# Two-layer network: attention, gated recurrence, pooling attention, feed-forwards, RMS norms

A Trainium2 kernel in raw Bass, and a series of changes to it. Each change is traced through the code, then its result is given.

The kernel streams 167 weight pieces through four `raw` buffers; the scalar engine copies each into a high part `w_hi`, the vector engine subtracts to get the low part `w_lo`, and the tensor engine multiplies with both. The stages run in sequence: relative-bias attention, a feed-forward, a gated recurrence, two more feed-forwards, a mixture of rotary attention and pooling, and a last feed-forward, with RMS norms between them. Each engine has its own instruction queue, and most scratch values share one SBUF tensor `work`, carved up by `at(kib, ...)`. Order between queues comes only from counting semaphores: `landed` for arrived weights, `hi_done` and `lo_done` for split pieces, `used` for consumed ones, and many smaller ones per stage. `sync` refills a `raw` buffer for piece n once `lo_done` has reached `n - RAW + 1`.

## The inputs

The reference program's inputs, by name, type and shape:

~~~text
x: float32 [1, 256, 1024]
norm_mix: float32 [2, 1024]
norm_mlp: float32 [2, 1024]
attn_w_qkv: float32 [1, 1024, 3072]
attn_w_o: float32 [1, 1024, 1024]
attn_rel_bias: float32 [1, 16, 257]
rec_w_in: float32 [1, 1024, 2048]
rec_b_in: float32 [1, 2048]
rec_conv_w: float32 [1, 4, 1024]
rec_conv_b: float32 [1, 1024]
rec_w_ga: float32 [1, 8, 128, 128]
rec_b_ga: float32 [1, 8, 128]
rec_w_gx: float32 [1, 8, 128, 128]
rec_b_gx: float32 [1, 8, 128]
rec_a_param: float32 [1, 1024]
rec_w_o: float32 [1, 1024, 1024]
rec_b_o: float32 [1, 1024]
mlp_w1: float32 [2, 1024, 4096]
mlp_w2: float32 [2, 4096, 1024]
norm_final: float32 [1024]
ffn1_norm_2: float32 [1, 1024]
ffn1_w_gate_2: float32 [1, 1024, 2816]
ffn1_w_up_2: float32 [1, 1024, 2816]
ffn1_w_down_2: float32 [1, 2816, 1024]
mix_norm_2: float32 [1, 1024]
w_in_2: float32 [1, 1024, 1280]
sink_logits_2: float32 [1, 8]
pool_w_2: float32 [1, 4, 128, 128]
pool_scale_2: float32 [1, 512]
w_out_2: float32 [1, 1024, 1024]
ffn2_norm_2: float32 [1, 1024]
ffn2_w_gate_2: float32 [1, 1024, 2816]
ffn2_w_up_2: float32 [1, 1024, 2816]
ffn2_w_down_2: float32 [1, 2816, 1024]
final_norm_2: float32 [1024]
~~~

## The kernel

This version passes the check below. Parts that the changes do not touch are left out, as marked.

~~~python
from dataclasses import dataclass, field
import numpy as np
import concourse.bass as bass
from concourse import mybir
F32 = mybir.dt.float32
F32R = mybir.dt.float32r
BF16 = mybir.dt.bfloat16
ACT = mybir.ActivationFunctionType
ALU = mybir.AluOpType
P = 128
S = 256
T = S // P
D = 1024
KB = D // P
EPS = 1e-6
HD = 64
QSCALE = HD ** -0.5
N_HEADS, CHUNK, MAX_REL = 16, 64, 128
CONV = 4
D_FF, D_FF_2 = 4096, 2816
HEADS_2, KV_2, WINDOW, ROT, THETA = 8, 2, 128, 16, 500000.0
POOL_WINDOWS = (2, 4, 8, 16)
PG = len(POOL_WINDOWS)
BAND0 = P - max(POOL_WINDOWS) // 2
BAND1 = P + max(POOL_WINDOWS) // 2
NEG = -1e30
ER, FAR = 384, 2 * MAX_REL
TERMS = 9
PIECE = 2048
RING = 4
RAW = 4
LOOK = RING - 1
HALVED = 4
WARM = 40
HALF = D // 2
VECTORS = [("norm_mix0", 8), ("norm_mlp0", 8), ("norm_mix1", 8), ("norm_mlp1", 8), ("norm_final", 8),
           ("ffn1_norm", 8), ("mix_norm", 8), ("ffn2_norm", 8), ("b_in", 16), ("conv_b", 8), ("b_ga", 8),
           ("b_gx", 8), ("a_param", 8), ("conv_w", 8 * CONV), ("pool_scale", PG)]
L0, M0, L1, M1, F1, X2, F2 = range(7)
SPREAD = {j: i + 1 for i, j in enumerate((L0, L1, F1, X2, F2))}
SCALED = {L1: 1, F1: 2, X2: 3}
@dataclass
class Ffn:
# ... lines 44 to 49 left out
    def each(self):
        return self.nu + 1
    @property
    def bufs(self):
        return 3 if self.nu == 1 else 2
    def sums(self, p, i):
        return (self.g0 if self.nu == 1 else 2 * self.g0 - G_NU2) + self.nu * p + i + 1
    def banks(self, p, i):
        b = 4 + 2 * (p % 2 if self.nu == 1 else i)
        return b, b + 1
    def ups(self, p):
        return self.n0 if p == 0 else self.n0 + self.each * p - 1
    def down(self, p):
        return self.n0 + self.each * (p + 2) - 2 if p < self.pairs - 1 else self.n0 + self.each * self.pairs - 1
N_V, N_QK, N_WO = 0, 4, 12
FM0 = Ffn(M0, 16, 1, 16, 0)
N_REC, N_RO = 48, 56
FM1 = Ffn(M1, 60, 1, 16, 16)
FF1 = Ffn(F1, 92, 2, 11, 32)
N_MIX, N_OUT = 125, 130
FF2 = Ffn(F2, 134, 2, 11, 43)
TOTAL = 167
G_NU2 = 32
def bcast(ap, *dims):
    return bass.AP(tensor=ap.tensor, offset=ap.offset, ap=[list(ap.ap[0])] + [list(d) for d in dims])
def pair(ap):
    return ap.rearrange("p (b s) -> p b s", b=2)
def r32(ap):
    return ap.bitcast(F32)
def build(nc, A, out):
    def sb(name, shape, dt=F32):
        return nc.alloc_sbuf_tensor(name, shape, dt)[tuple(slice(None) for _ in shape)]
# ... lines 82 to 109 left out
    work = nc.alloc_sbuf_tensor("work", [P, work_bytes // 4], F32)
    bank = [nc.alloc_psum_tensor(f"bank{i}", [P, 512], F32)[:, :] for i in range(8)]
    acc = [[bank[0], bank[1]], [bank[2], bank[3]]]
    def at(kib, *shape):
        n, o = int(np.prod(shape)), int(kib * 256)
        assert (o + n) * 4 <= work_bytes, (kib, shape)
        v = work[:, o:o + n]
        if len(shape) == 1:
            return v
        names = "abcd"[:len(shape)]
        return v.rearrange(f"p ({' '.join(names)}) -> p {' '.join(names)}", **dict(zip(names, shape)))
    col_at, c = {}, 0
    for name, n in VECTORS:
        col_at[name], c = c, c + n
    def col(name, k):
        return cols[:, col_at[name] + k:col_at[name] + k + 1]
    def vec(name, i=0):
        return cols[:, col_at[name] + i * KB:col_at[name] + (i + 1) * KB]
    sem = nc.alloc_semaphore
    landed = [sem(f"landed{i}") for i in range(RAW)]
    hi_done, lo_done, used = sem("hi_done"), sem("lo_done"), sem("used")
    landed_first = [None] + [sem(f"landed_first{i}") for i in range(1, HALVED)]
    hi_first, lo_first = sem("hi_first"), sem("lo_first")
    x_in, h_in = [sem(f"x_in{i}") for i in range(4)], sem("h_in")
    landed_quarter, hi_quarter, lo_quarter = [sem(f"landed_quarter{i}") for i in range(3)], sem("hi_quarter"), \
        sem("lo_quarter")
    in_bias = [sem(f"in_bias{i}") for i in range(2)]
    in_cols, in_gate_a, in_gate_x, in_pool_w, in_sink, in_b_o, in_norm_final, in_norm_last, \
        in_rope, in_mask2, in_pool_m = (sem(f"in_{n}") for n in (
            "cols", "gate_a", "gate_x", "pool_w", "sink", "b_o", "norm_final", "norm_last", "rope",
            "mask2", "pool_m"))
    out_done = sem("out_done")
    consts = sem("consts")
    acc_done, h_added, ss_done = sem("acc_done"), sem("h_added"), sem("ss_done")
# ... lines 144 to 164 left out
    last_h, last_ss, last_var, last_root, last_r, last_hn, last_left, last_right = (sem(n) for n in (
        "last_h", "last_ss", "last_var", "last_root", "last_r", "last_hn", "last_left", "last_right"))
    def u_src(w, c):
        return w.rearrange("(k p) c -> p k c", p=P)[:, :, c:c + 2 * P]
    def d_src(w, r):
        return w[r:r + 2 * P, :].rearrange("(k p) c -> p k c", p=P)
    def ffn_pieces(ups, down, pairs):
        order = [u_src(w, 0) for w in ups]
        for p in range(1, pairs):
            order += [u_src(w, p * 2 * P) for w in ups]
            order.append(d_src(down, (p - 1) * 2 * P))
        return order + [d_src(down, (pairs - 1) * 2 * P)]
    def pool_src(i):
        return A["w_in2"][i * 4 * P:(i + 1) * 4 * P, 768:1280].rearrange("(k p) c -> p k c", p=P)
    def q_src(i):
        both = A["w_in2"].rearrange("(k p) c -> p k c", p=P)
        return [both[:, :, (2 * n + i) * P:(2 * n + i + 1) * P] for n in range(KV_2)]
    def heads_src(i, n):
        o = (n * 4 + 2 * i) * HD
        return A["w_out"][o:o + P, :].rearrange("(b p) c -> p b c", p=HD)
    pieces = [d_src(A["w_qkv"][:, 2 * D:3 * D], i * 2 * P) for i in range(4)]
    pieces += [u_src(A["w_qkv"], m % 2 * D + m // 2 * 2 * P) for m in range(8)]
    pieces += [d_src(A["w_o"], i * 2 * P) for i in range(4)]
    pieces += ffn_pieces([A["w1"][0]], A["w2"][0], FM0.pairs)
    pieces += [u_src(A["w_in"], m * 2 * P) for m in range(8)]
    pieces += [d_src(A["rec_w_o"], i * 2 * P) for i in range(4)]
    pieces += ffn_pieces([A["w1"][1]], A["w2"][1], FM1.pairs)
    pieces += ffn_pieces([A["f1_gate"], A["f1_up"]], A["f1_down"], FF1.pairs)
    pieces += [u_src(A["w_in2"], 512), q_src(0), pool_src(0), pool_src(1), q_src(1)]
    pieces += [d_src(A["w_out"], (2 + i) * 2 * P) for i in range(2)]
    pieces += [[heads_src(i, n) for n in range(KV_2)] for i in range(2)]
    pieces += ffn_pieces([A["f2_gate"], A["f2_up"]], A["f2_down"], FF2.pairs)
    assert len(pieces) == TOTAL
    def by_channel(n, to, here, *more):
        if n in (N_MIX + 1, N_MIX + 4):
            here = here.rearrange("p (n k c) -> p k n c", n=2, c=HD)
            to, *more = (x.rearrange("p (k n c) -> p k n c", n=2, c=HD) for x in (to, *more))
        return to, here, *more
    BY_HEAD = (N_MIX + 1, N_MIX + 4, N_OUT + 2, N_OUT + 3)
    x_home = at(32, KB + KB * S)
    gain_first, x_raw = x_home[:, 0:KB], x_home[:, KB:].rearrange("p (k s) -> p k s", k=KB)
    X_ENDS = [0, KB + S, KB + 2 * S, KB + 4 * S, KB + KB * S]
    junk, junk_first = at(0, 2 * T, HALF), at(24, 2 * T, HALF)
    turn_banks = [[bank[i] for i in {X2: (6, 7, 4, 5)}.get(j, (6, 7, 0, 2))] for j in range(7)]
    MIX_BANK = {0: 0, 1: 2, 4: 0}
    spread_bank = {L0: bank[7], L1: bank[7], F1: bank[1], X2: bank[7], F2: bank[1]}
    a_ = vec("a_param")
    spp, spn, gg = extra[:, 0:KB], extra[:, KB:2 * KB], extra[:, 2 * KB:3 * KB]
    conv_bias = extra[:, 3 * KB:]
    gains = [gain_first, vec("norm_mlp0"), vec("norm_mix1"), vec("norm_mlp1"), gg, vec("mix_norm"),
             vec("ffn2_norm")]
    tmp, low = [at(0, 2 * S), at(2, 2 * S), at(4, 2 * S)], at(12, 2 * S)
    sp = [at(46.5 + i / 16, KB) for i in range(6)]
    qT, kT, bias = at(24, KB, S), at(32, KB, S), at(8, N_HEADS, S)
    BP = S + CONV - 1
    xb, xc, rr, nt = at(4, KB, BP), at(13, KB, S), at(21, KB, S), at(29, KB, S)
    ig, sq = [at(37, 2, S), at(45, 2, S)], [at(39, 2, S), at(41, 2, S)]
    def blocks(x, p):
        return x[:, 2 * p:2 * p + 2, :]
    def rec_home(p):
        if p < 3:
            return pair(z_hi[:, p, :]), pair(z_lo[:, p, :])
        return blocks(xT_hi, p), blocks(xT_lo, p)
    bo_raw, bo_low = at(24, D), at(28, D)
    nf = at(8, D)
    q2, k2, v2 = at(24, 4, S), at(28, S), vbuf[:, :, 0:P]
    cs_t, mask2 = at(18, 2, S), at(32, T, S)
    pcT, dT, pool_m = at(4, T, 4 * P), at(8, PG, S), at(36, T, PG, S)
    kv = at(12, 2 * S)
    pc_bank, d_bank, y_bank = [bank[1], bank[3]], [bank[1], bank[3]], [bank[2], bank[1]]
    qf, tq = at(14, 2 * S), at(16, 2 * S)
    LANES = [*range(ROT // 2, ROT), *range(ROT // 2), *range(ROT, 32)]
# ... lines 237 to 250 left out
        def values(self, j, hd):
            n = hd if self.sinks else 2 * j + hd
            return slice(n * HD, (n + 1) * HD)
        def key(self, j):
            return self.k if self.sinks else self.k[:, j, :]
        def is_split(self, j):
            return j + 2 if self.sinks else 2 * j + 2
        def turn_bank(self, j, hd):
            return bank[0 if not self.sinks and hd and j < 5 else 7]
        def pp(self, j, hd):
            return self.homes[-1 if j == self.pairs - 1 else 0][hd]
        def cut(self, t):
            return slice(self.off[t], self.off[t] + self.widths[t])
    a1 = Heads("a1", KB, [P, S], qT, kT, vbuf, lambda j, hd, t: bias[:, 2 * j + hd, 0:[P, S][t]][:, ::-1],
               [at(3, 384), at(4.5, 384)], [[at(0, 384), at(1.5, 384)]], False)
    a2 = Heads("a2", HEADS_2 // 2, [S, S], q2, k2, v2, lambda j, hd, t: mask2[:, t, :],
               [at(34, 2 * S), at(44, 2 * S)],
               [[at(0, 2 * S), at(2, 2 * S)], [at(4, 2 * S), at(6, 2 * S)]], True)
    def qk_bank(m):
        return bank[4 + m] if m < 3 else bank[1 + m % 3]
    def qk_home(a, j):
        return [(zz[:, j % 2, 0:S], zz[:, 0 if a.sinks else j % 2, S:2 * S]) for zz in (z_hi, z_lo)]
    def o_home(slot):
        if slot == 0:
            return pair(z_hi[:, 2, :]), pair(z_lo[:, 2, :])
        here = slice(2 * slot, 2 * slot + 2)
        return xT_hi[:, here, :], xT_lo[:, here, :]
    def rms_pair():
        return bcast(rms, [0, 2], [1, S])
    def two(ap):
        return bcast(ap, [0, 2], [1, S])
    def row_bcast(a, n, rows=P):
        return bass.AP(tensor=a.tensor, offset=a.offset, ap=[[0, rows], [1, n]])
    def x_part(e, i):
        here = slice(X_ENDS[i], X_ENDS[i + 1])
        e.dma_start(x_home[:, here], A["x_turned"][:, here]).then_inc(x_in[i], 16)
    def first_quarter(e, i):
        k, here = i // 2, slice(i % 2 * HALF, (i % 2 + 1) * HALF)
        to, part = raw[0].rearrange("p (k c) -> p k c", k=2), pieces[0][:, k, here]
        e.dma_start(to[:, k, here], part).then_inc(landed_quarter[i] if i < 3 else landed[0], 16)
    def sync(e):
        def bias_part(i):
            heads = slice(i * N_HEADS // 2, (i + 1) * N_HEADS // 2)
            rows = bass.AP(tensor=A["er"].tensor, offset=A["er"].offset + heads.start * ER,
                           ap=[[1, P], [ER, N_HEADS // 2], [1, S]])
            e.dma_start(bias[:, heads, :], rows).then_inc(in_bias[i], 16)
        x_part(e, 0)
        for n, src in enumerate(pieces):
            if n >= RAW:
                e.wait_ge(lo_done, n - RAW + 1)
            if n in BY_HEAD:
                for i, part in enumerate(src):
                    if n < N_OUT:
                        here = raw[n % RAW].rearrange("p (n k c) -> p n k c", n=2, k=KB)[:, i, :, :]
                    else:
                        here = raw[n % RAW][i * HD:(i + 1) * HD, :].rearrange("p (k c) -> p k c", k=2)
                    e.dma_start(here, part).then_inc(landed[n % RAW], 16)
                continue
            dst = raw[n % RAW].rearrange("p (k c) -> p k c", k=src.shape[1])
            if n == 0:
                first_quarter(e, 1)
                first_quarter(e, 3)
                x_part(e, 2)
            elif n < HALVED:
                e.dma_start(dst[:, 0, :], src[:, 0, :]).then_inc(landed_first[n], 16)
                e.dma_start(dst[:, 1, :], src[:, 1, :]).then_inc(landed[n], 16)
                if n == 1:
                    x_part(e, 3)
            else:
                e.dma_start(dst, src).then_inc(landed[n % RAW], 16)
                if n == N_QK + 1:
                    e.dma_start(h, A["x"].rearrange("(t p) c -> p t c", p=P)).then_inc(h_in, 16)
                elif n == N_QK + 3:
                    bias_part(0)
                elif n == N_QK + 5:
                    bias_part(1)
        right = slice(HALF, D)
        for t in range(T):
            e.wait_ge(last_right, t + 1)
            e.dma_start(out[t * P:(t + 1) * P, right], res[:, t, right]).then_inc(out_done, 16)
        e.wait_ge(out_done, 64)
        e.nop()
    def scalar(e):
        def hi(n):
            e.wait_ge(landed[n % RAW], 16 * (n // RAW + 1 + sum(m <= n and (n - m) % RAW == 0 for m in BY_HEAD)))
            if n >= RING:
                e.wait_ge(used, n - RING + 1)
            e.activation(*by_channel(n, w_hi[n % RING], raw[n % RAW]), ACT.Copy).then_inc(hi_done, 1)
        def hi_part(n, kk):
            here = slice(kk * D, (kk + 1) * D)
            e.wait_ge(landed[n] if kk else landed_first[n], 16)
            e.activation(w_hi[n][:, here], raw[n][:, here], ACT.Copy).then_inc(hi_done if kk else hi_first, 1)
        def hi_quarter_of(half):
            here = slice(half * HALF, (half + 1) * HALF)
            e.wait_ge(landed_quarter[half] if half < 3 else landed[0], 16)
            e.activation(w_hi[0][:, here], raw[0][:, here], ACT.Copy).then_inc(hi_quarter if half < 3 else hi_done, 1)
        def x_hi(j, k):
            if j:
                e.wait_ge(turned, KB * (j - 1) + k + 1)
            else:
                e.wait_ge(x_in[2 if k < 4 else 3], 16)
            e.activation(xT_hi[:, k, :], turn_banks[j][k % 4][:, 0:S] if j else x_raw[:, k, :], ACT.Copy,
                         scale=gains[j][:, k:k + 1]).then_inc(xhi_done, 1)
        def square(j, half, t):
            if j:
                e.wait_ge(h_added, 4 * (j - 1) + 2 * half + t + 1)
            else:
                e.wait_ge(h_in, 16)
            i = 2 * half + t
            e.activation((junk if j else junk_first)[:, i, :], h[:, t, half * HALF:(half + 1) * HALF], ACT.Square,
                         accum_out=ssq[:, i:i + 1]).then_inc(ss_done, 1)
        def turn(j, later):
# ... lines 363 to 390 left out
        def normed_squares():
            for t in range(T):
                e.wait_ge(hn_done, t + 1)
                e.activation(at(16 + 4 * t, D), h[:, t, :], ACT.Square, accum_out=ssq2[:, t:t + 1]).then_inc(hn_ss, 1)
        def feed_forward(f, beside=None):
            if f.nu == 2:
                low_leaves(f, 0, 0)
# ... lines 398 to 421 left out
        def split_qk(a, j):
            if j >= 2:
                e.wait_ge(a.s, 2 * j - 2)
            q_hi, k_hi = qk_home(a, j)[0]
            e.activation(q_hi, a.q[:, j, :], ACT.Copy).then_inc(a.qkhi, 1)
            if not a.sinks:
                e.activation(k_hi, a.key(j), ACT.Copy).then_inc(a.qkhi, 1)
# ... lines 429 to 457 left out
                    p_ = a.pp(j, hd)[:, a.cut(t)]
                    ex = e.activation(p_, p_, ACT.Exp, bias=nm[:, c:c + 1], accum_out=sm[:, c:c + 1])
                ex.then_inc(a.ex, 1)
                scale_weights(a, j, hd)
        def split_o(a, m):
            e.wait_ge(a.oo, 2 * m + 2)
            if m == 1:
                e.wait_ge(used, N_QK + 8)
            e.activation(o_home(m)[0], blocks(a.q, m), ACT.Copy).then_inc(mix_hi, 1)
        first_quarter(e, 0)
        x_part(e, 1)
        first_quarter(e, 2)
        e.wait_ge(consts, 4)
        e.activation(tiny[:, 0, 0:1], ones[:, 0:1], ACT.Copy)
        hi_quarter_of(0)
        hi_quarter_of(1)
        hi_quarter_of(2)
        hi_quarter_of(3)
        e.dma_start(cols, A["cols"]).then_inc(in_cols, 16)
        x_hi(L0, 2)
        x_hi(L0, 3)
        for kk in range(2):
            hi_part(1, kk)
        for k in range(4, KB):
            x_hi(L0, k)
        for n in (2, 3):
            for kk in range(2):
                hi_part(n, kk)
        e.wait_ge(sp_step, 2)
        e.activation(sp[2], sp[1], ACT.Exp).then_inc(sp_exp, 1)
        hi(4)
        hi(5)
        for half in range(2):
            for t in range(T):
                square(L0, half, t)
        hi(6)
        for t in range(T):
            e.wait_ge(v_closed, t + 1)
            e.wait_ge(rstd_done, SPREAD[L0])
            for half in range(2):
                if t and half:
                    e.wait_ge(used, N_V + 4)
                e.activation(vbuf[:, t, half * 512:(half + 1) * 512], acc[t][half], ACT.Copy,
                             scale=rstd[:, t:t + 1]).then_inc(v_done, 1)
        hi(7)
        hi(8)
        for m in range(2, 8):
            if m % 2 == 0:
                e.wait_ge(qk_left, m)
                split_qk(a1, m - 2)
                split_qk(a1, m - 1)
            hi(N_QK + m + LOOK)
            if m > 2:
                copy_turned(a1, m - 3)
# ... lines 512 to 528 left out
        def bias_hi():
            e.wait_ge(in_b_o, 16)
            e.activation(b_o, bo_raw, ACT.Copy).then_inc(bo_hi, 1)
            e.activation(both, ones[:, 0:P], ACT.Copy).then_inc(bo_hi, 1)
# ... lines 533 to 535 left out
        def gates(n):
            dst = bank[n % 4]
            e.wait_ge(gates_done, n + 1)
            e.activation(rr[:, n, :], dst[:, 0:S], ACT.Sigmoid, bias=col("b_ga", n)).then_inc(r_done, 1)
            if n >= 4:
                e.wait_ge(bx_done, n // 2 - 1)
# ... lines 542 to 551 left out
        def decays(p):
            for n in (2 * p, 2 * p + 1):
                e.wait_ge(nt_done, n + 1)
                e.activation(rr[:, n, :], rr[:, n, :], ACT.Exp, scale=spn[:, n:n + 1]).then_inc(a_done, 1)
# ... lines 556 to 610 left out
        def d_leave(p):
            e.wait_ge(pool_d, p + 1)
            e.activation(dT[:, 2 * p:2 * p + 2, :], pair(d_bank[p]), ACT.Copy).then_inc(d_left, 1)
# ... lines 614 to 676 left out
        for t in range(T):
# ... lines 678 to 690 left out
            e.wait_ge(last_left, t + 1)
            e.dma_start(out[t * P:(t + 1) * P, 0:HALF], res[:, t, 0:HALF]).then_inc(out_done, 16)
    def vector(e):
        def lo(n):
            e.wait_ge(hi_done, n + 1)
            low_, here, high = by_channel(n, w_lo[n % RING], raw[n % RAW], r32(w_hi[n % RING]))
            e.tensor_tensor(low_, here, high, ALU.subtract).then_inc(lo_done, 1)
# ... lines 698 to 702 left out
        def lo_quarter_of(half):
            here = slice(half * HALF, (half + 1) * HALF)
            if half < 3:
                e.wait_ge(hi_quarter, half + 1)
            else:
                e.wait_ge(hi_done, 1)
            e.tensor_tensor(w_lo[0][:, here], raw[0][:, here], r32(w_hi[0][:, here]),
                            ALU.subtract).then_inc(lo_quarter if half < 3 else lo_done, 1)
        def add(j, n_next, half, t):
            here = slice(half * HALF, (half + 1) * HALF)
# ... lines 713 to 727 left out
        def variance(j):
            e.wait_ge(ss_done, 4 * j + 4)
            e.tensor_tensor(var, ssq[:, 0:2], ssq[:, 2:4], ALU.add).then_inc(ss_both, 1)
            e.wait_ge(ss_both, j + 1)
            e.tensor_scalar(var, var, 1.0 / D, EPS, ALU.mult, ALU.add).then_inc(var_done, 1)
        def diags(j):
            if j == F1:
                e.wait_ge(rstd_both, 1)
            else:
                e.wait_ge(rstd_done, SPREAD[j])
            for t in range(T):
                e.tensor_scalar(diag[:, t, :], ident, rstd[:, t:t + 1], None, ALU.mult).then_inc(diag_done, 1)
        def turn(j, n_next, ahead=LOOK - 1):
# ... lines 741 to 754 left out
            if j in SPREAD and j != F1:
                diags(j)
        def spread(j):
            e.wait_ge(spread_done, SPREAD[j])
            e.tensor_copy(rms, spread_bank[j][:, 0:S]).then_inc(rms_done, 1)
# ... lines 760 to 798 left out
        def normed_variance():
            e.wait_ge(hn_ss, 2)
            e.tensor_scalar(var, ssq2, 1.0 / D, EPS, ALU.mult, ALU.add).then_inc(hn_var, 1)
        def both_rstds():
            e.wait_ge(hn_rstd, 1)
            e.wait_ge(hn_done, 2)
            e.tensor_tensor(rstd, rstd, rstd2, ALU.mult).then_inc(rstd_both, 1)
        def feed_forward(f, beside=None):
            if f.nu == 2:
                sums(f, 0, 0, tmp[0])
# ... lines 809 to 843 left out
        def split_qk(a, j):
            (q_hi, k_hi), (q_lo, k_lo) = qk_home(a, j)
            e.wait_ge(a.qkhi, a.is_split(j) - (0 if a.sinks else 1))
            e.tensor_tensor(q_lo, a.q[:, j, :], r32(q_hi), ALU.subtract).then_inc(a.qklo, 1)
            if not a.sinks:
                e.wait_ge(a.qkhi, a.is_split(j))
                e.tensor_tensor(k_lo, a.key(j), r32(k_hi), ALU.subtract).then_inc(a.qklo, 1)
# ... lines 851 to 870 left out
        def factor(a, j, hd):
            c = slice(2 * hd, 2 * hd + 2)
            e.wait_ge(a.ex, 2 * j + hd + 1)
            if a.sinks:
                e.wait_ge(a.es, 2 * j + hd + 1)
                e.tensor_tensor(sm[:, c], sm[:, c], es[:, c], ALU.add).then_inc(a.sa, 1)
                e.wait_ge(a.sa, 2 * j + hd + 1)
            if j:
                e.wait_ge(a.pn, 2 * j - 1 + hd)
            e.reciprocal(rc[:, c], sm[:, c]).then_inc(a.rc, 1)
# ... lines 881 to 886 left out
        def keep_o(a, j):
            e.wait_ge(a.pv, j + 1)
            e.wait_ge(a.qklo, a.is_split(j))
            e.tensor_copy(a.q[:, j, :], bank[6][:, 0:S]).then_inc(a.oo, 1)
        def split_o(a, m):
            high, low = o_home(m)
            e.wait_ge(mix_hi, m + 1)
            e.tensor_tensor(low, blocks(a.q, m), r32(high), ALU.subtract).then_inc(mix_lo, 1)
        def sp0():
            return e.tensor_scalar(sp[0], a_, -1.0, None, ALU.mult)
# ... lines 897 to 916 left out
        steps_made = [2]
        def small_steps():
            e.wait_ge(sp_exp, 1)
            while True:
                e.wait_ge(sp_step, steps_made[0])
                step = next(small, None)
                if step is None:
                    return
                step.then_inc(sp_step, 1)
                steps_made[0] += 1
        def qk_leave(m):
            to = (kT if m % 2 else qT)[:, m // 2 * 2:m // 2 * 2 + 2, :]
            e.wait_ge(used, N_QK + m + 1)
            e.scalar_tensor_tensor(out=to, in0=pair(qk_bank(m)), scalar=1.0 if m % 2 else QSCALE,
                                   in1=rms_pair(), op0=ALU.mult, op1=ALU.mult).then_inc(qk_left, 1)
        def beside(a, j, first_waits=()):
            if j:
                copy_turned(a, j - 1)
            for hd in range(2):
                mask_and_max(a, j, hd)
        def x_hi_first(k):
            e.wait_ge(x_in[k], 16)
            e.tensor_scalar(xT_hi[:, k, :], x_raw[:, k, :], gains[L0][:, k:k + 1], None, ALU.mult).then_inc(x_first, 1)
        x_hi_first(0)
        x_lo(L0, 0)
# ... lines 942 to 946 left out
        lo_quarter_of(3)
        x_lo(L0, 2)
        x_lo(L0, 3)
        for kk in range(2):
            lo_part(1, kk)
        for k in range(4, KB):
            x_lo(L0, k)
        for n in (2, 3):
            for kk in range(2):
                lo_part(n, kk)
        e.wait_ge(in_cols, 16)
        sp0().then_inc(sp_step, 1)
        e.wait_ge(sp_step, 1)
        e.tensor_tensor(sp[1], a_, sp[0], ALU.min).then_inc(sp_step, 1)
        lo(4)
        lo(5)
        variance(L0)
        diags(L0)
        lo(6)
        spread(L0)
        e.wait_ge(rms_done, SPREAD[L0])
        qk_leave(0)
        lo(7)
        qk_leave(1)
        e.wait_ge(v_done, 4)
        e.wait_ge(bias_done, 1)
        for m in range(2, 8):
            j = m - 2
            if j == 4:
                e.wait_ge(bias_done, 2)
            if j:
                qk_leave(m - 1)
            if j % 2 == 0:
                split_qk(a1, j)
            if j == 0:
                lo(N_QK + 4)
            beside(a1, j)
            factor(a1, j, 0)
            if j % 2 == 0:
                split_qk(a1, j + 1)
            if m == 6:
                split_o(a1, 0)
            lo(N_QK + m + LOOK)
            factor(a1, j, 1)
            if j:
                keep_o(a1, j - 1)
        qk_leave(7)
        split_o(a1, 1)
        split_qk(a1, 6)
        beside(a1, 6)
        factor(a1, 6, 0)
        split_qk(a1, 7)
        factor(a1, 6, 1)
        lo(N_WO + LOOK)
        keep_o(a1, 5)
        copy_turned(a1, 6)
# ... lines 1003 to 1005 left out
        factor(a1, 7, 0)
        lo(N_WO + 1 + LOOK)
        factor(a1, 7, 1)
        copy_turned(a1, 7)
        keep_o(a1, 6)
        keep_o(a1, 7)
        split_o(a1, 3)
        lo(N_WO + 2 + LOOK)
        def bias_split():
            small_steps()
            e.tensor_tensor(firsts, ident[:, 0:2], ident[:, 32:34], ALU.add).then_inc(bo_rest, 1)
            for i in (2, 3):
                e.wait_ge(bo_rest, i - 1)
                e.tensor_tensor(firsts, firsts, ident[:, 32 * i:32 * i + 2], ALU.add).then_inc(bo_rest, 1)
            e.wait_ge(bo_hi, 1)
            e.tensor_tensor(bo_low, bo_raw, r32(b_o), ALU.subtract).then_inc(bo_rest, 1)
            e.wait_ge(bo_rest, 4)
            e.tensor_scalar(bo_low, bo_low, firsts[:, 1:2], None, ALU.mult).then_inc(bo_rest, 1)
            e.wait_ge(bo_rest, 5)
            e.scalar_tensor_tensor(out=b_o, in0=r32(b_o), scalar=firsts[:, 0:1], in1=bo_low, op0=ALU.mult,
                                   op1=ALU.add).then_inc(bo_done, 1)
# ... lines 1027 to 1029 left out
        def x_pair(p):
            e.wait_ge(used, N_REC + p + 1)
            e.tensor_tensor(xb[:, 2 * p:2 * p + 2, CONV - 1:], pair(bank[4 + p % 3]), rms_pair(),
                            ALU.mult).then_inc(x_left, 1)
# ... lines 1034 to 1042 left out
        def y_pair(p):
            e.wait_ge(used, N_REC + 4 + p + 1)
            e.tensor_tensor(xb[:, 2 * p:2 * p + 2, 0:S], pair(bank[[5, 6, 7, 4][p]]), rms_pair(),
                            ALU.mult).then_inc(y_left, 1)
        def mults(p):
            e.wait_ge(sq_done, p + 1)
            e.scalar_tensor_tensor(out=blocks(nt, p), in0=sq[p % 2], scalar=1.0, in1=blocks(nt, p), op0=ALU.add,
                                   op1=ALU.mult).then_inc(m_done, 1)
        def inflow(p):
            e.wait_ge(mult_done, p + 1)
            e.wait_ge(bx_done, p + 1)
            e.tensor_tensor(blocks(xc, p), blocks(xc, p), blocks(nt, p), ALU.mult).then_inc(b_done, 1)
        def scan(n):
            e.wait_ge(b_done, n // 2 + 1)
            e.tensor_tensor_scan(nt[:, n, :], rr[:, n, :], xc[:, n, :], 0.0, ALU.mult, ALU.add).then_inc(hs_done, 1)
        def mixed(p):
            e.wait_ge(y_done, 2 * p + 2)
            e.wait_ge(hs_done, 2 * p + 2)
            e.tensor_tensor(blocks(xc, p), xb[:, 2 * p:2 * p + 2, 0:S], blocks(nt, p), ALU.mult).then_inc(o_done, 1)
        def mixed_lo(p):
            home, low = rec_home(p)
            e.wait_ge(mix_hi, 4 + p + 1)
            e.tensor_tensor(low, blocks(xc, p), r32(home), ALU.subtract).then_inc(mix_lo, 1)
# ... lines 1066 to 1121 left out
        turn(X2, N_MIX)
        def mix_leave(m, dst, scale=1.0):
            e.wait_ge(used, N_MIX + m + 1)
            e.scalar_tensor_tensor(out=dst, in0=pair(bank[MIX_BANK[m]]), scalar=scale, in1=rms_pair(), op0=ALU.mult,
                                   op1=ALU.mult).then_inc(mix_left, 1)
        def rope(n, dst, src, x, c, s_):
            e.wait_ge(mix_left, n + 1)
            if n:
                e.wait_ge(rope_done, n)
            e.stream_shuffle(x, src, LANES).then_inc(lanes_done, 1)
            e.tensor_tensor(dst, src, c, ALU.mult).then_inc(cos_done, 1)
            e.wait_ge(lanes_done, n + 1)
            e.tensor_tensor(x, x, s_, ALU.mult).then_inc(sin_done, 1)
            e.wait_ge(cos_done, n + 1)
            e.wait_ge(sin_done, n + 1)
            e.tensor_tensor(dst, dst, x, ALU.add).then_inc(rope_done, 1)
        def rope_q(i):
            rope(1 + i, q2[:, 2 * i:2 * i + 2, :], pair(qf), pair(tq), two(cos), two(sin))
# ... lines 1140 to 1145 left out
        def masks(j):
            for hd in range(2):
                mask_and_max(a2, j, hd)
        def o_rest(j):
            e.wait_ge(mix_hi, 13 + j)
            e.tensor_tensor(xT_lo[:, 4 + j, :], bank[6][:, 0:S] if j else q2[:, 0, :], r32(xT_hi[:, 4 + j, :]),
                            ALU.subtract).then_inc(mix_lo, 1)
# ... lines 1153 to 1206 left out
        for t in range(T):
# ... lines 1208 to 1225 left out
            e.wait_ge(last_hn, t + 1)
            e.tensor_scalar(res[:, t, HALF:], hn[:, t, HALF:], rstd[:, t:t + 1], None, ALU.mult).then_inc(last_right, 1)
    def gpsimd(e):
        def rstds(j):
            e.wait_ge(var_done, j + 1)
            e.tensor_tensor(rstd, var, minus_half, ALU.pow).then_inc(rstd_done, 1)
# ... lines 1232 to 1250 left out
        def bx(p):
            e.wait_ge(ig_done, 2 * p + 2)
            e.tensor_tensor(blocks(xc, p), blocks(xc, p), ig[p % 2], ALU.mult).then_inc(bx_done, 1)
# ... lines 1254 to 1262 left out
        e.wait_ge(var_done, M1 + 1)
        e.dma_start(nf, row_bcast(A["norm_final"], D)).then_inc(in_norm_final, 16)
        rstds(F1)
        e.wait_ge(hn_var, 1)
# ... lines 1267 to 1273 left out
    def tensor(e):
        def split(n):
            e.wait_ge(hi_done, n + 1)
            e.wait_ge(lo_done, n + 1)
        def u_block(n, k, dst):
            whi = w_hi[n % RING].rearrange("p (k c) -> p k c", k=KB)
            wlo = w_lo[n % RING].rearrange("p (k c) -> p k c", k=KB)
# ... lines 1281 to 1310 left out
        def first_wide_piece(j, n, banks):
# ... lines 1312 to 1319 left out
            mm.then_inc(used, 1)
        def u_piece(n, dst, between=None):
            split(n)
            for k in range(KB):
# ... lines 1324 to 1344 left out
        def from_xT(i):
            return lambda kk, t: (xT_hi[:, 2 * i + kk, t * P:(t + 1) * P], xT_lo[:, 2 * i + kk, t * P:(t + 1) * P])
        def from_z(s):
            return lambda kk, t: (z_hi[:, s, kk * S + t * P:kk * S + (t + 1) * P],
                                  z_lo[:, s, kk * S + t * P:kk * S + (t + 1) * P])
# ... lines 1350 to 1370 left out
        def closing_tokens(one, two, closed, halves=(0, 1)):
# ... lines 1372 to 1374 left out
            d_part(n2, lhs2, 1, (0, 1), (1,), last=True).then_inc(used, 1)
        def first_u_piece(j, n, dst):
            split(n)
            for k in range(KB):
# ... lines 1379 to 1383 left out
            mm.then_inc(used, 1)
        def spread(j):
            for t in range(T):
                e.wait_ge(diag_done, 2 * SPREAD[j] - 1 + t)
                sp_ = e.matmul(spread_bank[j][:, t * P:(t + 1) * P], ones[:, 0:P], diag[:, t, :], start=True, stop=True)
            sp_.then_inc(spread_done, 1)
        def feed_forward(f, j_next):
# ... lines 1391 to 1396 left out
            def z_ready(p):
                e.wait_ge(zhi_done, f.g0 + p + 1)
                e.wait_ge(zlo_done, f.g0 + p + 1)
# ... lines 1400 to 1419 left out
            else:
                for t, half in ((0, 0), (1, 0), (0, 1)):
                    d_part(*one, t, (0, 1), (half,))
                z_ready(p)
                closing(two, j_next, lambda: d_part(*one, 1, (0, 1), (1,)).then_inc(used, 1))
        def scores(a, j):
            (q_hi, k_hi), (q_lo, k_lo) = qk_home(a, j)
            e.wait_ge(a.qklo, a.is_split(j))
            if j:
                e.wait_ge(a.tm, 4 * j)
            for t in range(T):
                w, tok = a.widths[t], slice(t * P, (t + 1) * P)
                for i, (q, k) in enumerate(((q_hi, k_hi), (q_hi, k_lo), (q_lo, k_hi))):
                    for hd in range(2):
                        r = slice(hd * HD, (hd + 1) * HD)
                        mm = e.matmul(bank[4 + hd][:, a.cut(t)], q[r, tok], k[r, 0:w], start=(i == 0), stop=(i == 2))
                        if (t, i) == (T - 1, 2):
                            mm.then_inc(a.s, 1)
# ... lines 1438 to 1474 left out
        def v_part(n, kk, halves, high, low):
            if n == 0:
                e.wait_ge(x_first, kk + 1)
            else:
                e.wait_ge(xhi_done, KB * L0 + 2 * n + kk - 1)
            e.wait_ge(*high)
            v_products(n, kk, halves, False, False, (n, kk) == (0, 0))
            e.wait_ge(xlo_done, KB * L0 + 2 * n + kk + 1)
            v_products(n, kk, halves, True, False, False)
            e.wait_ge(*low)
# ... lines 1485 to 1491 left out
        for n in range(1, 4):
            v_part(n, 0, (0, 1), (hi_first, n), (lo_first, n))
            if n < 3:
                v_part(n, 1, (0, 1), (hi_done, n + 1), (lo_done, n + 1)).then_inc(used, 1)
        e.wait_ge(xlo_done, KB * L0 + KB)
        split(N_V + 3)
        d_part(N_V + 3, from_xT(3), 0, (1,), (0, 1), last=True).then_inc(v_closed, 1)
        d_part(N_V + 3, from_xT(3), 1, (1,), (0,), last=True).then_inc(v_closed, 1)
        d_part(N_V + 3, from_xT(3), 1, (1,), (1,), last=True).then_inc(used, 1)
        def qk_piece(m, steps=()):
            n, dst = N_QK + m, qk_bank(m)
            if m == 3:
                e.wait_ge(v_done, 4)
            elif m >= 6:
                e.wait_ge(qk_left, m - 2)
            split(n)
            for k in range(KB):
                mm = u_block(n, k, dst)
                if k == KB - 1:
                    mm.then_inc(used, 1)
                if steps and k in (3, 6):
                    steps[(3, 6).index(k)]()
        def nothing():
            pass
        e.wait_ge(consts, 4)
        qk_piece(0, (nothing, lambda: spread(L0)))
        qk_piece(1)
        qk_piece(2, (lambda: scores(a1, 0), nothing))
        e.wait_ge(rms_done, SPREAD[L0])
        e.wait_ge(bias_done, 1)
        def outputs(m):
            if m == 3:
                e.wait_ge(qk_left, 3)
            apply_normed(a1, m - 3)
        for m in range(3, 8):
            qk_piece(m, (lambda: (turn_weights(a1, m - 3, 0), turn_weights(a1, m - 3, 1), scores(a1, m - 2)),
                         lambda: outputs(m)))
        turn_weights(a1, 5, 0)
        e.wait_ge(mix_lo, 1)
        e.wait_ge(qk_left, 7)
        split(N_WO)
        d_part(N_WO, from_z(2), 0, (0, 1), (0, 1), True)
        scores(a1, 6)
        turn_weights(a1, 5, 1)
        e.wait_ge(mix_lo, 2)
        e.wait_ge(qk_left, 8)
        d_part(N_WO, from_z(2), 1, (0, 1), (0, 1), True).then_inc(used, 1)
        apply_normed(a1, 5)
        turn_weights(a1, 6, 0)
# ... lines 1541 to 1544 left out
        turn_weights(a1, 6, 1)
        d_part(N_WO + 1, from_xT(1), 1, (0, 1), (0, 1)).then_inc(used, 1)
        apply_normed(a1, 6)
        turn_weights(a1, 7, 0)
# ... lines 1549 to 1560 left out
        def gates(n):
            dst = bank[n % 4]
            e.wait_ge(conv_tap, 3 * n + 3)
            if n >= 4:
                e.wait_ge(ig_done, n - 3)
            e.matmul(dst[:, 0:S], gate_w[:, 0, n, :], xc[:, n, :], start=True, stop=True)
            e.matmul(dst[:, S:2 * S], gate_w[:, 1, n, :], xc[:, n, :], start=True, stop=True).then_inc(gates_done, 1)
        first_u_piece(L1, N_REC, bank[4])
        u_piece(N_REC + 1, bank[5], {3: lambda: spread(L1)})
# ... lines 1570 to 1595 left out
        e.wait_ge(mix_lo, 4 + 4)
        closing(two, M1, lambda: d_part(*one, 1, (0, 1), (1,)).then_inc(used, 1))
        feed_forward(FM1, F1)
        feed_forward(FF1, X2)
# ... lines 1600 to 1686 left out
        def _(e):
            sync(e)
        @block.scalar
        def _(e):
            scalar(e)
        @block.vector
        def _(e):
            vector(e)
        @block.gpsimd
        def _(e):
            gpsimd(e)
        @block.tensor
        def _(e):
            tensor(e)
def shape_constants():
# ... lines 1702 to 1717 left out
    for g, w in enumerate(POOL_WINDOWS):
        for i in range(2):
            lo, hi = np.clip(t - w // 2 + i, 0, S), np.clip(t + w // 2 + i, 0, S)
            pool_m[g] += np.where((s >= lo) & (s < hi), 0.5 / (hi - lo), 0.0).astype(f)
        pool_m[g] -= np.eye(S, dtype=f)
    pool_m = np.ascontiguousarray(pool_m.reshape(PG, T, P, S).transpose(2, 1, 0, 3))
    return {"rope": rope, "mask2": mask, "pool_m": pool_m}
def kernel(**inputs):
    import concourse.bacc as bacc
    from concourse.bass_utils import run_bass_kernel_spmd
    def flat(name, *shape):
        return np.ascontiguousarray(inputs[name]).reshape(shape)
    nm, nl = inputs["norm_mix"], inputs["norm_mlp"]
    vectors = {"norm_mix0": nm[0], "norm_mix1": nm[1], "norm_mlp0": nl[0], "norm_mlp1": nl[1],
               "norm_final": inputs["norm_final"], "ffn1_norm": inputs["ffn1_norm_2"],
               "mix_norm": inputs["mix_norm_2"], "ffn2_norm": inputs["ffn2_norm_2"], "b_in": inputs["rec_b_in"],
               "conv_b": inputs["rec_conv_b"], "b_ga": inputs["rec_b_ga"], "b_gx": inputs["rec_b_gx"],
               "a_param": inputs["rec_a_param"], "conv_w": inputs["rec_conv_w"],
               "pool_scale": inputs["pool_scale_2"]}
    rel = flat("attn_rel_bias", N_HEADS, 2 * MAX_REL + 1)
    arrays = {
        "x": flat("x", S, D), "x_turned": np.concatenate([np.asarray(vectors["norm_mix0"]).reshape(KB, P).T,
                                                        flat("x", S, KB, P).transpose(2, 1, 0).reshape(P, KB * S)], axis=1),
        "cols": np.ascontiguousarray(np.concatenate([np.asarray(vectors[n]).reshape(-1, P) for n, _ in VECTORS]).T),
        "norm_final": flat("norm_final", D), "w_qkv": flat("attn_w_qkv", D, 3 * D), "w_o": flat("attn_w_o", D, D),
        "er": np.concatenate([rel[:, 1:], np.repeat(rel[:, FAR:], ER - FAR, axis=1)], axis=1), "w_in": flat("rec_w_in", D, 2 * D),
        "w_ga": flat("rec_w_ga", KB, P, P), "w_gx": flat("rec_w_gx", KB, P, P), "rec_w_o": flat("rec_w_o", D, D),
        "b_o": flat("rec_b_o", D), "w1": flat("mlp_w1", 2, D, D_FF), "w2": flat("mlp_w2", 2, D_FF, D),
        "f1_gate": flat("ffn1_w_gate_2", D, D_FF_2), "f1_up": flat("ffn1_w_up_2", D, D_FF_2),
        "f1_down": flat("ffn1_w_down_2", D_FF_2, D), "w_in2": flat("w_in_2", D, 1280),
        "sink": flat("sink_logits_2", KV_2, HEADS_2 // KV_2).T.reshape(HEADS_2), "pool_w": flat("pool_w_2", PG, P, P),
        "w_out": flat("w_out_2", D, D), "f2_gate": flat("ffn2_w_gate_2", D, D_FF_2),
        "f2_up": flat("ffn2_w_up_2", D, D_FF_2), "f2_down": flat("ffn2_w_down_2", D_FF_2, D),
        "norm_last": flat("final_norm_2", D),
    }
    arrays.update(shape_constants())
    nc = bacc.Bacc("TRN2", target_bir_lowering=False, num_devices=1)
    A = {k: nc.dram_tensor(f"in_{k}", a.shape, F32, kind="ExternalInput").ap() for k, a in arrays.items()}
    out = nc.dram_tensor("out", (1, S, D), F32, kind="ExternalOutput").ap()
# ... lines 1757 to 1760 left out
~~~

## The check

Each version is built for the chip and then run in the instruction-level simulator with its race detector on. The run must end, and the outputs must be finite and agree with the reference within bounds. A version can fail by a data race (a PSUM bank conflict among them), a semaphore race, a deadlock, NaN or inf, wrong values, a read of memory that it has not written, or a refusal by the build. The simulator fills memory that was never written with NaN and refuses most reads of bytes that still belong to an earlier tile.

## Change 1, to the kernel above

~~~diff
--- before.py
+++ after.py
@@ -966,7 +966,7 @@
         spread(L0)
         e.wait_ge(rms_done, SPREAD[L0])
         qk_leave(0)
-        lo(7)
+        lo(6)
         qk_leave(1)
         e.wait_ge(v_done, 4)
         e.wait_ge(bias_done, 1)
@@ -979,8 +979,10 @@
             if j % 2 == 0:
                 split_qk(a1, j)
             if j == 0:
+                lo(N_QK + 3)
+            beside(a1, j)
+            if j == 0:
                 lo(N_QK + 4)
-            beside(a1, j)
             factor(a1, j, 0)
             if j % 2 == 0:
                 split_qk(a1, j + 1)
@@ -1513,9 +1515,9 @@
                     steps[(3, 6).index(k)]()
         def nothing():
             pass
+        qk_piece(0)
         e.wait_ge(consts, 4)
-        qk_piece(0, (nothing, lambda: spread(L0)))
-        qk_piece(1)
+        qk_piece(1, (lambda: spread(L0), nothing))
         qk_piece(2, (lambda: scores(a1, 0), nothing))
         e.wait_ge(rms_done, SPREAD[L0])
         e.wait_ge(bias_done, 1)
~~~

The change issues `lo(6)` after `qk_leave(0)`, places `lo(N_QK + 3)` before `beside(a1, 0)` and `lo(N_QK + 4)` after it, and moves the tensor queue's `spread(L0)` into `qk_piece(1)`. Two things are to be checked: whether each piece's `lo` runs exactly once so `lo_done` counts split pieces, and whether the `spread_done`, `lo_done` and `a.s` waits form no cycle across the queues.

`lo(n)` waits `hi_done` >= n + 1, reads `raw[n % RAW]` and adds 1 to `lo_done`; it has no wait on `landed`. The vector queue keeps `lo(6)` between `diags(L0)` and `spread(L0)` and now issues `lo(6)` again after `qk_leave(0)`. Pieces 0 to 5 bring `lo_done` to 6, and the first `lo(6)` brings it to 7. `sync` awaits exactly 7 for piece 10 (`n - RAW + 1`), then refills `raw[2]`, taking `landed[2]` from 32 to 48. The second `lo(6)` waits only `hi_done` >= 7, which rests on `landed[2]` at 32, so it may read `raw[2]` while piece 10 is being written there.

That second `lo(6)` also lifts `lo_done` to 8 with piece 7 unsplit, freeing `raw[3]` too soon. This is met later, because it needs the second `lo(6)` to have finished.

As for circles, the tensor queue's `spread(L0)` needs piece 5 and `diags(L0)`, and `scores(a1, 0)` needs `lo_done` 7 and the two `a.qklo` increments ahead of `beside(a1, 0)`. All are reached; the unsynchronised read of `raw[2]` remains.

Verdict: it fails with a data race.

Result: the version failed with a data race.

~~~text
RaceCondition: Single-core race (core 0)
READ(raw2) without proper synchronization with prior op WRITE(raw2) that updates landed2 to 48, but this READ only waited on landed2 >= 32. The prior op is SDMA packets on HWDGE queue of SP (qSPDynamicHW) engines 0,1,2,3,4,5,6,7,8,9,10,11,12,13,14,15 (#20 on engine 0).
Prior Instruction I-79 :  SP DMACopy wait:S[lo_done]>=7 out=[dt.float32@raw2_set:[[2048, 128], [256, 8], [1, 256]]] in=[dt.float32@in_w_qkv_set+768:[[3072, 128], [393216, 8], [1, 256]]] queue=qSPDynamicHW mode=Copy oob_is_err=True cce_op=AluOpType.bypass single_packet=False ant_dge_precooked=True  update:S[landed2]+=16
[cut]
~~~

## Change 2, to the kernel above

~~~diff
--- before.py
+++ after.py
@@ -31,7 +31,7 @@
 RAW = 4
 LOOK = RING - 1
 HALVED = 4
-WARM = 40
+WARM = 34
 HALF = D // 2
 VECTORS = [("norm_mix0", 8), ("norm_mlp0", 8), ("norm_mix1", 8), ("norm_mlp1", 8), ("norm_final", 8),
            ("ffn1_norm", 8), ("mix_norm", 8), ("ffn2_norm", 8), ("b_in", 16), ("conv_b", 8), ("b_ga", 8),
@@ -214,7 +214,7 @@
     gains = [gain_first, vec("norm_mlp0"), vec("norm_mix1"), vec("norm_mlp1"), gg, vec("mix_norm"),
              vec("ffn2_norm")]
     tmp, low = [at(0, 2 * S), at(2, 2 * S), at(4, 2 * S)], at(12, 2 * S)
-    sp = [at(46.5 + i / 16, KB) for i in range(6)]
+    sp = [at(7 + i / 16, KB) for i in range(6)]
     qT, kT, bias = at(24, KB, S), at(32, KB, S), at(8, N_HEADS, S)
     BP = S + CONV - 1
     xb, xc, rr, nt = at(4, KB, BP), at(13, KB, S), at(21, KB, S), at(29, KB, S)
@@ -281,20 +281,16 @@
         return bcast(ap, [0, 2], [1, S])
     def row_bcast(a, n, rows=P):
         return bass.AP(tensor=a.tensor, offset=a.offset, ap=[[0, rows], [1, n]])
-    def x_part(e, i):
-        here = slice(X_ENDS[i], X_ENDS[i + 1])
-        e.dma_start(x_home[:, here], A["x_turned"][:, here]).then_inc(x_in[i], 16)
-    def first_quarter(e, i):
-        k, here = i // 2, slice(i % 2 * HALF, (i % 2 + 1) * HALF)
-        to, part = raw[0].rearrange("p (k c) -> p k c", k=2), pieces[0][:, k, here]
-        e.dma_start(to[:, k, here], part).then_inc(landed_quarter[i] if i < 3 else landed[0], 16)
     def sync(e):
+        def x_part(i):
+            here = slice(X_ENDS[i], X_ENDS[i + 1])
+            e.dma_start(x_home[:, here], A["x_turned"][:, here]).then_inc(x_in[i], 16)
         def bias_part(i):
             heads = slice(i * N_HEADS // 2, (i + 1) * N_HEADS // 2)
             rows = bass.AP(tensor=A["er"].tensor, offset=A["er"].offset + heads.start * ER,
                            ap=[[1, P], [ER, N_HEADS // 2], [1, S]])
             e.dma_start(bias[:, heads, :], rows).then_inc(in_bias[i], 16)
-        x_part(e, 0)
+        x_part(0)
         for n, src in enumerate(pieces):
             if n >= RAW:
                 e.wait_ge(lo_done, n - RAW + 1)
@@ -308,21 +304,24 @@
                 continue
             dst = raw[n % RAW].rearrange("p (k c) -> p k c", k=src.shape[1])
             if n == 0:
-                first_quarter(e, 1)
-                first_quarter(e, 3)
-                x_part(e, 2)
+                for i in range(4):
+                    here = slice(i % 2 * HALF, (i % 2 + 1) * HALF)
+                    e.dma_start(dst[:, i // 2, here], src[:, i // 2, here]).then_inc(
+                        landed_quarter[i] if i < 3 else landed[0], 16)
+                    if i == 1:
+                        x_part(1)
+                x_part(2)
             elif n < HALVED:
                 e.dma_start(dst[:, 0, :], src[:, 0, :]).then_inc(landed_first[n], 16)
                 e.dma_start(dst[:, 1, :], src[:, 1, :]).then_inc(landed[n], 16)
                 if n == 1:
-                    x_part(e, 3)
+                    x_part(3)
             else:
                 e.dma_start(dst, src).then_inc(landed[n % RAW], 16)
                 if n == N_QK + 1:
                     e.dma_start(h, A["x"].rearrange("(t p) c -> p t c", p=P)).then_inc(h_in, 16)
-                elif n == N_QK + 3:
                     bias_part(0)
-                elif n == N_QK + 5:
+                elif n == N_QK + 4:
                     bias_part(1)
         right = slice(HALF, D)
         for t in range(T):
@@ -464,9 +463,6 @@
             if m == 1:
                 e.wait_ge(used, N_QK + 8)
             e.activation(o_home(m)[0], blocks(a.q, m), ACT.Copy).then_inc(mix_hi, 1)
-        first_quarter(e, 0)
-        x_part(e, 1)
-        first_quarter(e, 2)
         e.wait_ge(consts, 4)
         e.activation(tiny[:, 0, 0:1], ones[:, 0:1], ACT.Copy)
         hi_quarter_of(0)
@@ -490,7 +486,6 @@
         for half in range(2):
             for t in range(T):
                 square(L0, half, t)
-        hi(6)
         for t in range(T):
             e.wait_ge(v_closed, t + 1)
             e.wait_ge(rstd_done, SPREAD[L0])
@@ -499,6 +494,7 @@
                     e.wait_ge(used, N_V + 4)
                 e.activation(vbuf[:, t, half * 512:(half + 1) * 512], acc[t][half], ACT.Copy,
                              scale=rstd[:, t:t + 1]).then_inc(v_done, 1)
+        hi(6)
         hi(7)
         hi(8)
         for m in range(2, 8):
@@ -959,11 +955,12 @@
         e.wait_ge(sp_step, 1)
         e.tensor_tensor(sp[1], a_, sp[0], ALU.min).then_inc(sp_step, 1)
         lo(4)
+        small_steps()
         lo(5)
         variance(L0)
         diags(L0)
+        spread(L0)
         lo(6)
-        spread(L0)
         e.wait_ge(rms_done, SPREAD[L0])
         qk_leave(0)
         lo(7)
@@ -979,7 +976,7 @@
             if j % 2 == 0:
                 split_qk(a1, j)
             if j == 0:
-                lo(N_QK + 4)
+                lo(N_QK + m + LOOK - 1)
             beside(a1, j)
             factor(a1, j, 0)
             if j % 2 == 0:
@@ -1012,7 +1009,6 @@
         split_o(a1, 3)
         lo(N_WO + 2 + LOOK)
         def bias_split():
-            small_steps()
             e.tensor_tensor(firsts, ident[:, 0:2], ident[:, 32:34], ALU.add).then_inc(bo_rest, 1)
             for i in (2, 3):
                 e.wait_ge(bo_rest, i - 1)
@@ -1513,9 +1509,9 @@
                     steps[(3, 6).index(k)]()
         def nothing():
             pass
+        qk_piece(0)
         e.wait_ge(consts, 4)
-        qk_piece(0, (nothing, lambda: spread(L0)))
-        qk_piece(1)
+        qk_piece(1, (lambda: spread(L0), nothing))
         qk_piece(2, (lambda: scores(a1, 0), nothing))
         e.wait_ge(rms_done, SPREAD[L0])
         e.wait_ge(bias_done, 1)
~~~

The change issues all first loads from `sync`, loads `bias` earlier, moves `sp` to 7 KiB, runs `small_steps` after `lo(4)`, lowers `WARM`, and reorders `hi(6)`, `lo(6)` and `spread(L0)`. Two things are to be checked: whether `sp` stays untouched by other writers until `small_steps` ends, and whether `hi(6)` after the `vbuf` copies and `lo(6)` after `spread(L0)` leave no circular wait.

`sp` spans 7 to 7.35 KiB of `work`. The vector queue raises `sp_step` to 2 before `lo(4)`; the scalar Exp that raises `sp_exp` waits for that 2 and stands ahead of `hi(4)`. `small_steps()` after `lo(4)` thus finds its input coming, and its loop awaits `sp_step` for every step, the last included, before returning. Meanwhile `x_home` fills 32 to 40.03 KiB, `bias` 8 to 24 and `junk_first` 24 to 32; the `a1` homes take 0 to 3 and its `pt` buffers 3 to 6. `junk` row 3, at 6 to 8 KiB, is written only by squares after `L0`, which read `h` with the attention added, and the attention needs `qk_leave(0)`, later on this queue. Nothing touches `sp` in time.

`hi(6)` follows the `vbuf` copies, which need `v_closed`, `used` 4 and `rstd_done` 1. These rest on pieces 0 to 3 and on `variance(L0)`, behind `lo(5)` and the squares. `spread(L0)` on the vector queue needs `qk_piece(1)`: `split` at 6 and `diag_done` 2. None needs piece 6. `lo(6)` then awaits `hi_done` 7, and only `qk_piece(2)` and later work awaits it. No circle closes.

Verdict: it passes the check.

Result: the version passed the check.

## Change 3, to the kernel above

~~~diff
--- before.py
+++ after.py
@@ -31,7 +31,7 @@
 RAW = 4
 LOOK = RING - 1
 HALVED = 4
-WARM = 40
+WARM = 34
 HALF = D // 2
 VECTORS = [("norm_mix0", 8), ("norm_mlp0", 8), ("norm_mix1", 8), ("norm_mlp1", 8), ("norm_final", 8),
            ("ffn1_norm", 8), ("mix_norm", 8), ("ffn2_norm", 8), ("b_in", 16), ("conv_b", 8), ("b_ga", 8),
@@ -130,8 +130,8 @@
     hi_done, lo_done, used = sem("hi_done"), sem("lo_done"), sem("used")
     landed_first = [None] + [sem(f"landed_first{i}") for i in range(1, HALVED)]
     hi_first, lo_first = sem("hi_first"), sem("lo_first")
-    x_in, h_in = [sem(f"x_in{i}") for i in range(4)], sem("h_in")
-    landed_quarter, hi_quarter, lo_quarter = [sem(f"landed_quarter{i}") for i in range(3)], sem("hi_quarter"), \
+    x_in, h_in = [sem(f"x_in{i}") for i in range(3)], sem("h_in")
+    landed_quarter, hi_quarter, lo_quarter = [sem(f"landed_quarter{i}") for i in range(2)], sem("hi_quarter"), \
         sem("lo_quarter")
     in_bias = [sem(f"in_bias{i}") for i in range(2)]
     in_cols, in_gate_a, in_gate_x, in_pool_w, in_sink, in_b_o, in_norm_final, in_norm_last, \
@@ -284,10 +284,6 @@
     def x_part(e, i):
         here = slice(X_ENDS[i], X_ENDS[i + 1])
         e.dma_start(x_home[:, here], A["x_turned"][:, here]).then_inc(x_in[i], 16)
-    def first_quarter(e, i):
-        k, here = i // 2, slice(i % 2 * HALF, (i % 2 + 1) * HALF)
-        to, part = raw[0].rearrange("p (k c) -> p k c", k=2), pieces[0][:, k, here]
-        e.dma_start(to[:, k, here], part).then_inc(landed_quarter[i] if i < 3 else landed[0], 16)
     def sync(e):
         def bias_part(i):
             heads = slice(i * N_HEADS // 2, (i + 1) * N_HEADS // 2)
@@ -308,14 +304,15 @@
                 continue
             dst = raw[n % RAW].rearrange("p (k c) -> p k c", k=src.shape[1])
             if n == 0:
-                first_quarter(e, 1)
-                first_quarter(e, 3)
-                x_part(e, 2)
+                for i in range(2):
+                    here = slice(i * HALF, (i + 1) * HALF)
+                    e.dma_start(dst[:, 0, here], src[:, 0, here]).then_inc(landed_quarter[i], 16)
+                e.dma_start(dst[:, 1, :], src[:, 1, :]).then_inc(landed[0], 16)
             elif n < HALVED:
                 e.dma_start(dst[:, 0, :], src[:, 0, :]).then_inc(landed_first[n], 16)
                 e.dma_start(dst[:, 1, :], src[:, 1, :]).then_inc(landed[n], 16)
                 if n == 1:
-                    x_part(e, 3)
+                    x_part(e, 2)
             else:
                 e.dma_start(dst, src).then_inc(landed[n % RAW], 16)
                 if n == N_QK + 1:
@@ -342,13 +339,13 @@
             e.activation(w_hi[n][:, here], raw[n][:, here], ACT.Copy).then_inc(hi_done if kk else hi_first, 1)
         def hi_quarter_of(half):
             here = slice(half * HALF, (half + 1) * HALF)
-            e.wait_ge(landed_quarter[half] if half < 3 else landed[0], 16)
+            e.wait_ge(landed_quarter[half] if half < 2 else landed[0], 16)
             e.activation(w_hi[0][:, here], raw[0][:, here], ACT.Copy).then_inc(hi_quarter if half < 3 else hi_done, 1)
         def x_hi(j, k):
             if j:
                 e.wait_ge(turned, KB * (j - 1) + k + 1)
             else:
-                e.wait_ge(x_in[2 if k < 4 else 3], 16)
+                e.wait_ge(x_in[1 if k < 4 else 2], 16)
             e.activation(xT_hi[:, k, :], turn_banks[j][k % 4][:, 0:S] if j else x_raw[:, k, :], ACT.Copy,
                          scale=gains[j][:, k:k + 1]).then_inc(xhi_done, 1)
         def square(j, half, t):
@@ -464,11 +461,9 @@
             if m == 1:
                 e.wait_ge(used, N_QK + 8)
             e.activation(o_home(m)[0], blocks(a.q, m), ACT.Copy).then_inc(mix_hi, 1)
-        first_quarter(e, 0)
-        x_part(e, 1)
-        first_quarter(e, 2)
         e.wait_ge(consts, 4)
         e.activation(tiny[:, 0, 0:1], ones[:, 0:1], ACT.Copy)
+        x_part(e, 1)
         hi_quarter_of(0)
         hi_quarter_of(1)
         hi_quarter_of(2)
@@ -962,11 +957,10 @@
         lo(5)
         variance(L0)
         diags(L0)
-        lo(6)
         spread(L0)
         e.wait_ge(rms_done, SPREAD[L0])
         qk_leave(0)
-        lo(7)
+        lo(6)
         qk_leave(1)
         e.wait_ge(v_done, 4)
         e.wait_ge(bias_done, 1)
@@ -979,8 +973,10 @@
             if j % 2 == 0:
                 split_qk(a1, j)
             if j == 0:
+                lo(N_QK + 3)
+            beside(a1, j)
+            if j == 0:
                 lo(N_QK + 4)
-            beside(a1, j)
             factor(a1, j, 0)
             if j % 2 == 0:
                 split_qk(a1, j + 1)
@@ -1513,9 +1509,9 @@
                     steps[(3, 6).index(k)]()
         def nothing():
             pass
+        qk_piece(0)
         e.wait_ge(consts, 4)
-        qk_piece(0, (nothing, lambda: spread(L0)))
-        qk_piece(1)
+        qk_piece(1, (lambda: spread(L0), nothing))
         qk_piece(2, (lambda: scores(a1, 0), nothing))
         e.wait_ge(rms_done, SPREAD[L0])
         e.wait_ge(bias_done, 1)
~~~

The change regroups the first loads under three `x_in` and two `landed_quarter` semaphores, lowers `WARM`, and reorders `lo(6)`, `lo(7)`, `lo(8)` and the tensor queue's `spread(L0)`. Two things are to be checked: whether the new `lo` order leaves no circular wait with `qk_piece` and `beside`, and whether the `x_part` calls, through `X_ENDS`, fill every `x_raw` block before its reader's `x_in` wait passes.

`lo(6)` now follows `qk_leave(0)`, `lo(7)` precedes `beside(a1, 0)` and `lo(8)` follows it, each once. `spread(L0)` sits in `qk_piece(1)`, whose `split` needs counts of 6, given by `lo(5)` and `hi(5)`. `qk_piece(2)` needs `lo_done` 7, and its `scores(a1, 0)` needs `a.qklo` 2 from `split_qk(a1, 0)`, ahead of `beside(a1, 0)`. No circle forms.

`X_ENDS` is not in the diff and stays 0, 264, 520, 1032, 2056. `x_part(e, 1)` fills columns 264 to 519, block 1 alone; `x_part(e, 2)` fills blocks 2 and 3. `x_part(e, 3)` is gone, so columns 1032 to 2055, blocks 4 to 7, have no writer.

On the scalar queue `x_hi(L0, 2)` comes first. It waits `x_in[1]`, raised for block 1, and reads block 2, whose transfer `sync` issues behind both halves of piece 1; no wait makes those bytes written. Even past that, `x_hi(L0, 4)` waits `x_in[2]`, raised for blocks 2 and 3, and reads block 4 of `x_raw`, a part of `work` that nothing has filled. The kernel reads unwritten memory.

Verdict: it reads memory that it has not written, or goes out of bounds.

Result: the version read memory that it had not written, or went out of bounds.

~~~text
RuntimeError: Attempt to read data for sbuf tensor work (id: 45) accessed memory that's uninitialized
~~~

## Change 4, to the kernel above

~~~diff
--- before.py
+++ after.py
@@ -183,7 +183,7 @@
         o = (n * 4 + 2 * i) * HD
         return A["w_out"][o:o + P, :].rearrange("(b p) c -> p b c", p=HD)
     pieces = [d_src(A["w_qkv"][:, 2 * D:3 * D], i * 2 * P) for i in range(4)]
-    pieces += [u_src(A["w_qkv"], m % 2 * D + m // 2 * 2 * P) for m in range(8)]
+    pieces += [A["w_qk"][m] for m in range(8)]
     pieces += [d_src(A["w_o"], i * 2 * P) for i in range(4)]
     pieces += ffn_pieces([A["w1"][0]], A["w2"][0], FM0.pairs)
     pieces += [u_src(A["w_in"], m * 2 * P) for m in range(8)]
@@ -306,7 +306,9 @@
                         here = raw[n % RAW][i * HD:(i + 1) * HD, :].rearrange("p (k c) -> p k c", k=2)
                     e.dma_start(here, part).then_inc(landed[n % RAW], 16)
                 continue
-            dst = raw[n % RAW].rearrange("p (k c) -> p k c", k=src.shape[1])
+            dst = raw[n % RAW]
+            if not N_QK <= n < N_WO:
+                dst = dst.rearrange("p (k c) -> p k c", k=src.shape[1])
             if n == 0:
                 first_quarter(e, 1)
                 first_quarter(e, 3)
@@ -342,13 +344,13 @@
             e.activation(w_hi[n][:, here], raw[n][:, here], ACT.Copy).then_inc(hi_done if kk else hi_first, 1)
         def hi_quarter_of(half):
             here = slice(half * HALF, (half + 1) * HALF)
-            e.wait_ge(landed_quarter[half] if half < 3 else landed[0], 16)
+            e.wait_ge(landed_quarter[half] if half < 2 else landed[0], 16)
             e.activation(w_hi[0][:, here], raw[0][:, here], ACT.Copy).then_inc(hi_quarter if half < 3 else hi_done, 1)
         def x_hi(j, k):
             if j:
                 e.wait_ge(turned, KB * (j - 1) + k + 1)
             else:
-                e.wait_ge(x_in[2 if k < 4 else 3], 16)
+                e.wait_ge(x_in[1 if k < 4 else 2], 16)
             e.activation(xT_hi[:, k, :], turn_banks[j][k % 4][:, 0:S] if j else x_raw[:, k, :], ACT.Copy,
                          scale=gains[j][:, k:k + 1]).then_inc(xhi_done, 1)
         def square(j, half, t):
@@ -1734,12 +1736,15 @@
                "conv_b": inputs["rec_conv_b"], "b_ga": inputs["rec_b_ga"], "b_gx": inputs["rec_b_gx"],
                "a_param": inputs["rec_a_param"], "conv_w": inputs["rec_conv_w"],
                "pool_scale": inputs["pool_scale_2"]}
+    w_qkv = flat("attn_w_qkv", D, 3 * D)
+    w_qk = np.stack([w_qkv[:, c:c + 2 * P].reshape(KB, P, 2 * P).transpose(1, 0, 2).reshape(P, PIECE)
+                     for c in (m % 2 * D + m // 2 * 2 * P for m in range(8))])
     rel = flat("attn_rel_bias", N_HEADS, 2 * MAX_REL + 1)
     arrays = {
         "x": flat("x", S, D), "x_turned": np.concatenate([np.asarray(vectors["norm_mix0"]).reshape(KB, P).T,
                                                         flat("x", S, KB, P).transpose(2, 1, 0).reshape(P, KB * S)], axis=1),
         "cols": np.ascontiguousarray(np.concatenate([np.asarray(vectors[n]).reshape(-1, P) for n, _ in VECTORS]).T),
-        "norm_final": flat("norm_final", D), "w_qkv": flat("attn_w_qkv", D, 3 * D), "w_o": flat("attn_w_o", D, D),
+        "norm_final": flat("norm_final", D), "w_qkv": w_qkv, "w_qk": w_qk, "w_o": flat("attn_w_o", D, D),
         "er": np.concatenate([rel[:, 1:], np.repeat(rel[:, FAR:], ER - FAR, axis=1)], axis=1), "w_in": flat("rec_w_in", D, 2 * D),
         "w_ga": flat("rec_w_ga", KB, P, P), "w_gx": flat("rec_w_gx", KB, P, P), "rec_w_o": flat("rec_w_o", D, D),
         "b_o": flat("rec_b_o", D), "w1": flat("mlp_w1", 2, D, D_FF), "w2": flat("mlp_w2", 2, D_FF, D),
~~~

The change packs the query and key weights on the host as `w_qk`, loads those pieces straight into `raw`, and alters the semaphores awaited in `hi_quarter_of` and `x_hi`. Two things are to be checked: whether each `hi_quarter_of` wait covers the `first_quarter` transfer that fills the part of `raw[0]` it reads, and whether each `x_hi` wait covers the `x_part` transfer that fills its `x_raw` block.

`first_quarter(e, i)` is unchanged: it fills `raw[0]` columns 512 i to 512 i + 511, with `landed_quarter[i]` for i below 3 and `landed[0]` for i = 3. `scalar` issues quarters 0 and 2, `sync` issues quarters 1 and 3. `hi_quarter_of(2)` reads columns 1024 to 1535, quarter 2, but now waits `landed[0]` >= 16. That count is raised by quarter 3 alone, and no wait names `landed_quarter[2]`. The Trainium skill's DMA page says that only the full completion count means that all data landed, and that placement on a queue is no substitute for that wait; here quarters 2 and 3 are issued from different queues, so the count of quarter 3 shows nothing about quarter 2. So the Copy into `w_hi[0]` may read quarter 2 while it is still being written: a race on `raw[0]`.

`X_ENDS` is unchanged too: `x_part(e, 1)` brings block 1, `x_part(e, 2)` blocks 2 and 3, `x_part(e, 3)` blocks 4 to 7. `x_hi` now waits `x_in[1]` for k = 2 and 3 and `x_in[2]` for k = 4 to 7, one transfer short each time. This second fault is met later, because `hi_quarter_of(2)` stands ahead of `x_hi(L0, 2)` on the scalar queue.

Verdict: it fails with a data race.

Result: the version failed with a data race.

~~~text
RaceCondition: Single-core race (core 0)
READ(raw0) without proper synchronization with prior op WRITE(raw0) that updates landed_quarter2 to 16, but this READ only waited on landed_quarter2 >= 0. The prior op is SDMA packets on HWDGE queue of Activation (qActDynamicHW) engines 0,1,2,3,4,5,6,7,8,9,10,11,12,13,14,15 (#2 on engine 0).
Prior Instruction I-406 : ACT DMACopy out=[dt.float32@raw0_set+1024:[[2048, 128], [1, 512]]] in=[dt.float32@in_w_qkv_set+395264:[[3072, 128], [1, 512]]] queue=qActDynamicHW mode=Copy oob_is_err=True cce_op=AluOpType.bypass single_packet=False ant_dge_precooked=True  update:S[landed_quarter2]+=16
[cut]
~~~
